# A change to a kernel

A Trainium2 kernel in Tile for eight cores. Each change is traced through the code before it is run; then its result is given, and at the end why.

## The inputs

From the reference program:

~~~python
D_MODEL = 1024
BATCH = 1
SEQ = 512
DEPTH = 2
GRID_W = 64
HEAD_DIM = 64
EPS = 1e-6
NA_HEADS = 6
NA_WIN_H = 8
NA_WIN_W = 16
A_WIDTH = NA_HEADS * HEAD_DIM
MLA_HEADS = 6
MLA_Q_RANK = 256
MLA_KV_RANK = 128
MLA_NOPE = 64
MLA_ROPE = 32
MLA_QK = MLA_NOPE + MLA_ROPE
MLA_V = 64
B_WIDTH = MLA_HEADS * MLA_V
ROPE_THETA = 10000.0
Q_BLOCK = 128
CONV_GROUPS = 4
CONV_CH = CONV_GROUPS * HEAD_DIM
CONV_W = 3
C_WIDTH = CONV_CH
D_MIX = A_WIDTH + B_WIDTH + C_WIDTH
IN_SIZES = (A_WIDTH, A_WIDTH, A_WIDTH, MLA_Q_RANK, MLA_KV_RANK, MLA_ROPE, C_WIDTH, C_WIDTH, C_WIDTH)
IN_COLS = sum(IN_SIZES)
N_EXPERTS = 16
EXPERT_FF = 1024
CAPACITY_FACTOR = 2
kernel_name = 'hybrid_natten_mla_shortconv_ec_moe'
_drawn_inputs = setup_float32
def setup_float32(seed: int = 0) -> dict:
    key = jax.random.key(0)
    ks = jax.random.split(key, 22)
    f32 = jnp.float32
    def nrm(k, shape, scale):
        return jax.random.normal(k, shape, f32) * scale
    def gain(k, shape):
        return 1.0 + 0.05 * jax.random.normal(k, shape, f32)
    res_scale = (2 * DEPTH) ** -0.5
    return {
        'x': nrm(ks[0], (BATCH, SEQ, D_MODEL), 1.0),
        'norm_mix': gain(ks[1], (DEPTH, D_MODEL)),
        'w_in': nrm(ks[2], (DEPTH, D_MODEL, IN_COLS), D_MODEL ** -0.5),
        'q_norm_a': gain(ks[3], (DEPTH, HEAD_DIM)),
        'k_norm_a': gain(ks[4], (DEPTH, HEAD_DIM)),
        'rpb': nrm(ks[5], (DEPTH, NA_HEADS, 2 * NA_WIN_H - 1, 2 * NA_WIN_W - 1), 0.1),
        'cq_norm': gain(ks[6], (DEPTH, MLA_Q_RANK)),
        'w_uq': nrm(ks[7], (DEPTH, MLA_Q_RANK, MLA_HEADS * MLA_QK), MLA_Q_RANK ** -0.5),
        'ckv_norm': gain(ks[8], (DEPTH, MLA_KV_RANK)),
        'w_ukv': nrm(ks[9], (DEPTH, MLA_KV_RANK, MLA_HEADS * (MLA_NOPE + MLA_V)), MLA_KV_RANK ** -0.5),
        'q_norm_b': gain(ks[10], (DEPTH, MLA_QK)),
        'k_norm_b': gain(ks[11], (DEPTH, MLA_QK)),
        'conv_w': nrm(ks[12], (DEPTH, CONV_W, CONV_CH), CONV_W ** -0.5),
        'out_norm': gain(ks[13], (DEPTH, D_MIX)),
        'w_out': nrm(ks[14], (DEPTH, D_MIX, D_MODEL), D_MIX ** -0.5 * res_scale),
        'norm_ffn': gain(ks[15], (DEPTH, D_MODEL)),
        'w_router': nrm(ks[16], (DEPTH, D_MODEL, N_EXPERTS), D_MODEL ** -0.5),
        'b_router': nrm(ks[17], (DEPTH, N_EXPERTS), 0.01),
        'w_gate': nrm(ks[18], (DEPTH, N_EXPERTS, D_MODEL, EXPERT_FF), D_MODEL ** -0.5),
        'w_up': nrm(ks[19], (DEPTH, N_EXPERTS, D_MODEL, EXPERT_FF), D_MODEL ** -0.5),
        'w_down': nrm(ks[20], (DEPTH, N_EXPERTS, EXPERT_FF, D_MODEL), EXPERT_FF ** -0.5),
    }
def setup_float32(seed=0):
    import zlib
    import numpy as np
    out = dict(_drawn_inputs(seed))
    spreads = {}
    factors = {'b_router': 22.387}
    for name, (base, spread) in spreads.items():
        noise = np.random.default_rng([zlib.crc32(name.encode()), seed]).standard_normal(out[name].shape)
        drawn = base * np.exp(spread * noise) if base else spread * noise
        out[name] = jnp.asarray(drawn.astype(out[name].dtype))
    for name, factor in factors.items():
        out[name] = (out[name] * factor).astype(out[name].dtype)
    return out
def setup_inputs():
    return {k: jnp.asarray(v).astype(jnp.bfloat16) for k, v in setup_float32(0).items()}
~~~

## The kernel

This version passes the check below. Parts that the changes do not touch are left out, as marked.

~~~python
import ml_dtypes
import numpy as np
import concourse.bass as bass
from concourse import mybir
F32 = mybir.dt.float32
BF = mybir.dt.bfloat16
ALU = mybir.AluOpType
AF = mybir.ActivationFunctionType
AX = mybir.AxisListType
ALL = ("core_a", "core_b", "hbm")
GROUPS = [list(range(8))]
NEG = -30000.0
EPS = 1e-6
NRING = 12
def input_shard_spec():
    s = (None, ALL, None, None)
    return {"w_gate": s, "w_up": s, "w_down": s, "conv_w": (None, None, ALL)}
def _consts():
    bfd = ml_dtypes.bfloat16
    p = np.arange(128)
    hi, lo = p // 64, p % 64
    ident = np.eye(128, dtype=np.float32)
    iota = np.broadcast_to(np.arange(64, dtype=np.float32), (128, 64))
    cl, r = lo // 8, lo % 8
    krsel = np.zeros((128, 64), np.float32)
    for i in range(32):
        krsel[i, i] = 1.0
        krsel[(i + 16) % 32, 32 + i] = 1.0
    cbf = np.concatenate([ident, iota, krsel], axis=1).astype(bfd)
    oneh = np.zeros((8, 56), np.float32)
    for rr in range(8):
        oneh[7 - rr, 24 + rr] = 1.0
    J = (lo[:, None] == lo[None, :]).astype(np.float32)
    M0 = J * (hi[:, None] == 0)
    M1 = J * (hi[:, None] == 1)
    BO = (hi[:, None] == hi[None, :]).astype(np.float32)
    I2 = (lo[:, None] == np.arange(64)[None, :]).astype(np.float32)
    R = np.arange(8)
    idx = (r[None, :64] * 64 + R[:, None] * 8 + cl[None, :64]).astype(np.float32)
    idxrow = np.broadcast_to(idx.reshape(1, 512), (128, 512))
    idxcol = idx[:, lo].T
    nn = np.where(hi == 0, 256.0, 128.0)[:, None]
    one = np.ones((128, 1))
    eps = np.concatenate([nn * EPS, np.sqrt(nn), one * EPS, one * 64 * EPS, one * 96 * EPS, one * 256 * EPS, one * 384 * EPS, one], axis=1)
    col = np.arange(32)
    kc = np.broadcast_to(np.where(col % 8 < 4, 0.5 * (4 * (col // 16) + col % 4), 0.0), (128, 32))
    cf = np.concatenate([J, eps, ident, BO, M0, M1, I2, np.ones((128, 128)), idxcol, kc], axis=1).astype(np.float32)
    inv = 10000.0 ** (-np.arange(16, dtype=np.float32) / 16)
    T = np.arange(4)[None, :] * 128 + p[:, None]
    s = (T % 8) * 64 + T // 8
    ang = s[:, :, None].astype(np.float32) * inv[None, None, :]
    co, si = np.cos(ang), np.sin(ang)
    rot = np.concatenate([co, co, -si, si], axis=2).astype(np.float32)
    c = np.arange(4)[None, :] * 16 + p[:, None] // 8
    st = np.clip(c - 8, 0, 48)
    kc = np.arange(4)[:, None] * 16 - 8 + np.arange(32)[None, :]
    ok = (kc[None] >= st[:, :, None]) & (kc[None] < st[:, :, None] + 16)
    mask = np.repeat(np.where(ok, 0.0, NEG), 8, axis=2)
    return cbf, cf, oneh.astype(bfd), rot, mask.astype(bfd), idxrow.astype(np.float32).copy()
def bc(ap, n):
    return ap.unsqueeze(len(ap.shape)).to_broadcast(list(ap.shape) + [n])
def kernel(tc, ins, outs):
    nc = tc.nc
    V, A, G, SP = nc.vector, nc.scalar, nc.gpsimd, nc.sync
    cbf_np, cf_np, oneh_np, rot_np, mask_np, idxrow_np = _consts()
    cbf_d = nc.inline_tensor(cbf_np, "cbf_c")
    cf_d = nc.inline_tensor(cf_np, "cf_c")
    oneh_d = nc.inline_tensor(oneh_np, "oneh_c")
    rot_d = nc.inline_tensor(rot_np, "rot_c")
    mask_d = nc.inline_tensor(mask_np, "mask_c")
    idxrow_d = nc.inline_tensor(idxrow_np, "idxrow_c")
    pid = nc.partition_id()
    hd = pid % 6
    def dap(name, off, dims):
        return bass.AP(ins[name], off, dims)
    def sync_dep(a, b):
        tc.add_manual_dep(a.ins, b.ins.name, mybir.DependencyInfo(mybir.DependencyClass.Sync, mybir.DependencyReason.DATA), reason="pace")
    with tc.sbuf_pool(name="sb", bufs=1) as sb, tc.sbuf_pool(name="wk", bufs=2) as wk, tc.sbuf_pool(name="f2p", bufs=4) as f2p, tc.sbuf_pool(name="rg", bufs=NRING) as rg, tc.psum_pool(name="pp", bufs=7) as pp, tc.psum_pool(name="pw", bufs=1) as pw:
        def ps(dt=F32):
            return pp.tile([128, 512 if dt == F32 else 1024], dt, name="ps", tag="ps")
        def f2(name):
            return f2p.tile([128, 512], F32, name=name, tag="f2")
        stream = []
        depth = [2]
        def wdma(out, in_):
            d = SP.dma_start(out=out, in_=in_)
            stream.append(d)
            if len(stream) > depth[0]:
                sync_dep(d, stream[-1 - depth[0]])
            return d
        ring = {}
        units = []
        for l in range(2):
            units += [("lat", l), ("na", l), ("out", l, 0), ("out", l, 1)]
            units += [(n, l, e, q) for n in ("w_gate", "w_up") for q in range(2) for e in range(2)]
            units += [("w_down", l, e, q) for q in range(2) for e in range(2)]
        nxt = [0]
        def load_unit(u):
            w = rg.tile([128, 8, 512], BF, name="ring", tag="ring")
# ... lines 100 to 108 left out
                for q in range(2):
                    ds.append(wdma(w[:, 4 * q:4 * q + 4, 0:416], src[:, 4 * q:4 * q + 4, 1152:1568]))
            elif u[0] == "na":
                src = ins["w_in"][l].rearrange("(k p) c -> p k c", p=128)
                for t in range(3):
                    ds.append(wdma(w[:, :, t * 64:t * 64 + 64], src[:, :, bass.ds(hd * 64 + t * 384, 64)]))
                for t in range(3):
                    ds.append(wdma(w[:, :, 192 + t * 32:224 + t * 32], src[:, :, bass.ds(pid * 32 + (1568 + t * 256), 32)]))
            elif u[0] == "w_down":
                src = ins["w_down"][l, u[2]].rearrange("(k p) f -> p k f", p=128)
                for dh in range(2):
                    o = dh * 512 + u[3] * 256
                    ds.append(wdma(w[:, :, dh * 256:dh * 256 + 256], src[:, :, o:o + 256]))
            else:
                src = ins[u[0]][l, u[2]].rearrange("(k p) f -> p k f", p=128)
                for q in range(2):
                    ds.append(wdma(w[:, 4 * q:4 * q + 4, :], src[:, 4 * q:4 * q + 4, u[3] * 512:u[3] * 512 + 512]))
            ring[u] = w
            return ds
        def prefetch(n, gate=None):
            for _ in range(n):
                if nxt[0] < len(units):
                    ds = load_unit(units[nxt[0]])
                    if gate is not None:
                        for d in ds[:4]:
                            sync_dep(d, gate)
                        gate = None
                    nxt[0] += 1
        A.preload_act_table_set("natural_log_exp_and_others")
        xb = sb.tile([128, 512], BF, name="xb")
        xv = ins["x"][0].rearrange("(r n c) (h f) -> n h c r f", r=8, n=8, c=8, h=2)
        cf = sb.tile([128, cf_np.shape[1]], F32, name="cf")
        grow = sb.tile([128, 2, 2, 512], BF, name="grow")
        cbf = sb.tile([128, cbf_np.shape[1]], BF, name="cbf")
        A.dma_start(out=xb[0:64, :], in_=xv[bass.ds(pid, 1), 0].squeeze(0))
        A.dma_start(out=xb[64:128, :], in_=xv[bass.ds(pid, 1), 1].squeeze(0))
        SP.dma_start(out=cf[:, 0:136], in_=cf_d[:, 0:136])
        for h in range(2):
            gd = SP.dma_start(out=grow[h * 64:(h + 1) * 64, 0], in_=dap("norm_mix", h * 512, [[0, 64], [1024, 2], [1, 512]]))
        gd = A.dma_start(out=cbf[:], in_=cbf_d[:, :])
        prm = sb.tile([32, 128], BF, name="prm")
        V.memset(prm[:], 0.0)
        prefetch(1)
        w16 = sb.tile([8, 2, 6, 248], BF, name="w16", tag="bigB")
        for l in range(2):
            SP.dma_start(out=w16[:, l], in_=dap("rpb", l * 2790, [[31, 8], [465, 6], [1, 248]]))
        oneh = sb.tile([8, 56], BF, name="oneh")
        SP.dma_start(out=oneh[:], in_=oneh_d[:, :])
        prefetch(1, gd)
        prc = sb.tile([6, 128], BF, name="prc")
        pq = sb.tile([128, 6], F32, name="pq")
        G.dma_start(out=prc[0:4, :], in_=ins["cq_norm"][:, :].rearrange("l (h p) -> (l h) p", p=128))
        G.dma_start(out=prc[4:6, :], in_=ins["ckv_norm"][:, :])
        wuq_b = sb.tile([128, 2, 2, 96], BF, name="wuq_b")
        for l in range(2):
            G.dma_start(out=wuq_b[:, l], in_=ins["w_uq"][l].rearrange("(k p) c -> p k c", p=128)[:, :, bass.ds(hd * 96, 96)])
        wukv = sb.tile([128, 2, 128], BF, name="wukv")
        G.dma_start(out=wukv[:], in_=ins["w_ukv"][:, :, bass.ds(hd * 128, 128)].rearrange("l p c -> p l c"))
        for i, nm in enumerate(("q_norm_a", "k_norm_a", "q_norm_b", "k_norm_b")):
            G.dma_start(out=prm[6 + 2 * i:8 + 2 * i, 0:96 if i > 1 else 64], in_=ins[nm][:, :])
        rot = f2("rot")
        ropg = sb.tile([128, 2, 2, 32], BF, name="ropg")
        mask = sb.tile([128, 4, 256], BF, name="mask", tag="mask")
        prg = sb.tile([12, 128], BF, name="prg")
        def mid_params(gate):
            d = A.dma_start(out=prm[14:20, 0:32], in_=ins["conv_w"][:, :, :].rearrange("l t c -> (l t) c"))
            sync_dep(d, gate)
            A.dma_start(out=prm[20:24, :], in_=dap("out_norm", 768, [[1024, 2], [128, 2], [1, 128]]))
            d = SP.dma_start(out=rot[:, 0:256].rearrange("p (b c) -> p b c", b=4), in_=rot_d[:, :, :])
            sync_dep(d, gate)
            for i, nm in enumerate(("q_norm_b", "k_norm_b")):
                SP.dma_start(out=ropg[:, i], in_=dap(nm, 64, [[0, 128], [96, 2], [1, 32]]))
            SP.dma_start(out=mask[:], in_=mask_d[:, :, :])
        brow = sb.tile([128, 2, 16], BF, name="brow")
        wr = sb.tile([128, 2, 8, 16], BF, name="wr")
        idxrow = f2("idxrow")
        def late_params():
            G.dma_start(out=cf[:, 136:], in_=cf_d[:, 136:])
            for l in range(2):
                for z in range(2):
                    G.dma_start(out=prg[6 * l:6 * l + 6, z * 64:z * 64 + 64], in_=dap("out_norm", l * 1024 + z * 384, [[64, 6], [1, 64]]))
            G.dma_start(out=brow[:], in_=dap("b_router", 0, [[0, 128], [16, 2], [1, 16]]))
            for l in range(2):
                G.dma_start(out=wr[:, l], in_=ins["w_router"][l].rearrange("(k p) e -> p k e", p=128))
            for h in range(2):
                G.dma_start(out=grow[h * 64:(h + 1) * 64, 1], in_=dap("norm_ffn", h * 512, [[0, 64], [1024, 2], [1, 512]]))
            G.dma_start(out=idxrow[:], in_=idxrow_d[:, :])
        J = cf[:, 0:128]
        neps, sqn, e1, e64, e96, e256, e384, ec1 = (cf[:, 128 + i:129 + i] for i in range(8))
        identf = cf[:, 136:264]
        BO = cf[:, 264:392]
        M = [cf[:, 392:520], cf[:, 520:648]]
        I2 = cf[:, 648:712]
        onesf = cf[:, 712:840]
        idxcol = cf[:, 840:848]
        kc = cf[:, 848:880]
        ident = cbf[:, 0:128]
        iota = cbf[:, 128:192]
        krsel = cbf[0:32, 192:256]
        x = sb.tile([128, 512], F32, name="x")
        def allgather(out_ap, in_ap, pat, key="repeat"):
            with tc.collective(replica_groups=GROUPS, shared_outs=[out_ap], sems=1) as cc:
                inc = cc.remote_dma_broadcast_einops(out_ap, in_ap, remote_sem=cc.sems[0], **{key: pat})
                cc.wait_inc(cc.sems[0], inc if isinstance(inc, int) else 16, acquire=[out_ap])
        def rsq(out, in_, bias, scale=1.0):
            A.activation(out, in_, AF.Ln, bias=bias, scale=scale)
            return A.activation(out, out, AF.Exp, scale=-0.5)
        wps = pw.tile([128, 512], F32, name="warm")
        lastpe = [None]
        hTop = [None]
        lastexp = [None]
        class PE:
            @staticmethod
            def matmul(*a, **k):
                lastpe[0] = nc.tensor.matmul(*a, **k)
                return lastpe[0]
            @staticmethod
            def transpose(*a, **k):
                lastpe[0] = nc.tensor.transpose(*a, **k)
                return lastpe[0]
        T = PE
        def warm(n, after=None):
            with tc.issue_after(lastpe[0].ins):
                for i in range(n):
                    w = nc.tensor.matmul(wps[:], lhsT=ident, rhs=grow[:, 0].rearrange("p l f -> p (l f)")[:, 0:512], start=True, stop=True)
                    if after is not None and i == 0:
                        sync_dep(w, after)
            lastpe[0] = w
        def norm(gi, l, x):
            junk = wk.tile([128, 512], BF, name="junk", tag="junk")
            ss = wk.tile([128, 2], F32, name="ss", tag="ss")
# ... lines 240 to 247 left out
            r = wk.tile([128, 1], F32, name="r", tag="r")
            rsq(r[:], p[:, 0:1], e1)
            hn = sb.tile([128, 512], BF, name="hn", tag="hn")
            V.scalar_tensor_tensor(out=hn[:], in0=x[:], scalar=r[:], in1=grow[:, gi, l, :], op0=ALU.mult, op1=ALU.mult)
            pt = ps(BF)
            for c in range(4):
                T.transpose(pt[:, c * 128:(c + 1) * 128], hn[:, c * 128:(c + 1) * 128], ident)
            hT = sb.tile([128, 4, 128], BF, name="hT", tag="hT")
            hTop[0] = V.tensor_copy(hT[:].rearrange("p c t -> p (c t)"), pt[:, 0:512])
            warm(2)
            return hn, hT
        def softmax(S, n, lsum, j):
            nm = wk.tile([128, 1], F32, name="nm", tag="nm")
            V.tensor_reduce(out=nm[:], in_=S[:, 0:n], axis=AX.X, op=ALU.max, negate=True)
            P = wk.tile([128, 512], BF, name="P", tag="P", bufs=3)
            lastexp[0] = A.activation(P[:, 0:n], S[:, 0:n], AF.Exp, bias=nm[:], accum_out=lsum[:, j:j + 1])
            return P
        X = sb.tile([128, 256], BF, name="Xc")
        V.memset(X[64:128, 0:128], 0.0)
        kTa = sb.tile([64, 640], BF, name="kTa")
        V.memset(kTa[:, 0:64], 0.0)
        V.memset(kTa[:, 576:640], 0.0)
        vx = sb.tile([128, 4, 64], BF, name="vx")
        V.memset(vx[0:64, 3], 0.0)
        V.memset(vx[64:128, 0], 0.0)
        up = sb.tile([32, 528], BF, name="up")
        V.memset(up[:, 0:1], 0.0)
        V.memset(up[:, 527:528], 0.0)
        pc = sb.tile([128, 32], F32, name="pc")
        pg = sb.tile([128, 12], F32, name="pg")
        gka = sb.tile([64, 2], F32, name="gka")
        gkb = sb.tile([96, 2], F32, name="gkb")
        gcv = sb.tile([128, 4], F32, name="gcv")
        dgw = sb.tile([32, 6, 32], BF, name="dgw")
        bob = sb.tile([128, 128], BF, name="bob")
        oneb = sb.tile([128, 128], BF, name="oneb")
        nind = sb.tile([128, 2], BF, name="nind")
        rope = sb.tile([128, 2, 2, 4, 64], F32, name="rope")
        wuq = sb.tile([128, 2, 2, 128], BF, name="wuq")
        w16t = sb.tile([8, 2, 47, 8], BF, name="w16t")
        V.memset(w16t[:], 0.0)
        biasM = sb.tile([128, 2, 4, 256], BF, name="biasM")
        tau = sb.tile([128, 8, 512], BF, name="tau")
        def derive_a():
            pt = ps(BF)
            T.transpose(pt[:, 0:6], prc[:], ident[0:6, 0:6])
            V.tensor_copy(pq[:], pt[:, 0:6])
            for l in range(2):
                for k in range(2):
                    A.activation(wuq[:, l, k, 0:96], wuq_b[:, l, k, :], AF.Copy, scale=pq[:, 2 * l + k:2 * l + k + 1])
                A.activation(wukv[:, l], wukv[:, l], AF.Copy, scale=pq[:, 4 + l:5 + l])
            wq4 = wuq[:].rearrange("p l k c -> p (l k) c")
            V.tensor_copy(wq4[:, :, 96:112], wq4[:, :, 80:96])
            V.tensor_copy(wq4[:, :, 112:128], wq4[:, :, 64:80])
        def derive_b():
            pt = ps(BF)
            T.transpose(pt[:, 0:32], prm[:], ident[0:32, 0:32])
            V.tensor_copy(pc[:], pt[:, 0:32])
            V.tensor_tensor(out=gka[:], in0=pc[0:64, 6:8], in1=pc[0:64, 8:10], op=ALU.mult)
            V.tensor_scalar(out=gka[:], in0=gka[:], scalar1=8.0, scalar2=None, op0=ALU.mult)
            V.memset(gkb[:], 96.0 ** 0.5)
            V.tensor_tensor(out=gkb[0:64, :], in0=pc[0:64, 10:12], in1=pc[0:64, 12:14], op=ALU.mult)
            V.tensor_scalar(out=gkb[0:64, :], in0=gkb[0:64, :], scalar1=96.0 ** 0.5, scalar2=None, op0=ALU.mult)
            V.tensor_scalar(out=gcv[:], in0=pc[:, 20:24], scalar1=16.0, scalar2=None, op0=ALU.mult)
            for t in range(3):
                G.tensor_tensor(out=dgw[:, t], in0=ident[0:32, 0:32], in1=pc[0:32, 14 + t:15 + t].to_broadcast([32, 32]), op=ALU.mult)
        def derive_rope(E, l):
            rv = rot[:, 0:256].rearrange("p (b c) -> p b c", b=4)
            if True:
                for i in range(2):
                    for o0, o1, i0, i1 in ((0, 32, 0, 32), (32, 48, 16, 32), (48, 64, 0, 16)):
                        E.tensor_tensor(out=rope[:, i, l, :, o0:o1], in0=rv[:, :, o0:o1], in1=ropg[:, i, l, i0:i1].unsqueeze(1).to_broadcast([128, 4, i1 - i0]), op=ALU.mult)
        def derive_c():
            pt = ps(BF)
            T.transpose(pt[:, 0:12], prg[:], ident[0:12, 0:12])
            V.tensor_scalar(out=pg[:], in0=pt[:, 0:12], scalar1=384.0 ** 0.5, scalar2=None, op0=ALU.mult)
            V.tensor_copy(bob[:], BO)
            V.memset(oneb[:], 1.0)
            for e in range(2):
                V.tensor_scalar(out=nind[:, e:e + 1], in0=M[e][:, 0:1], scalar1=0.0, scalar2=None, op0=ALU.mult)
                V.memset(nind[e * 64:e * 64 + 64, e:e + 1], -1.0)
        def derive_d():
            for t in range(3, 6):
                G.tensor_tensor(out=dgw[:, t], in0=ident[0:32, 0:32], in1=pc[0:32, 14 + t:15 + t].to_broadcast([32, 32]), op=ALU.mult)
        def derive_w(l):
            return V.tensor_copy(w16t[:, l, 8:39], w16[:, l, bass.ds(hd, 1), :].squeeze(1).rearrange("p (k o) -> p o k", k=8))
        def derive_bias(l):
            pb = ps()
            for i in range(4):
                for g in range(4):
                    c = 4 * g + i
                    T.matmul(pb[32 * g:32 * g + 32, 0:256], lhsT=oneh[:, 24 - 8 * i:56 - 8 * i], rhs=w16t[:, l, 15 - c:47 - c, :].rearrange("p o k -> p (o k)"), start=(i == 0), stop=(i == 3), tile_position=(0, 32 * g))
            return pb
        def derive_mask(l, pb, bs=range(4)):
            for b in bs:
                V.tensor_tensor(out=biasM[:, l, b], in0=mask[:, b], in1=pb[:, 0:256], op=ALU.add)
        def derive_tau():
            for R in range(8):
                V.tensor_scalar(out=tau[:, R, :], in0=idxrow[:], scalar1=idxcol[:, R:R + 1], scalar2=-1e-36, op0=ALU.is_lt, op1=ALU.mult)
        for l in range(2):
            wl, wn = ring["lat", l], ring["na", l]
            hn, hT = norm(0, l, Xp if l else xb)
            with tc.issue_after(hTop[0].ins):
                V.tensor_copy(x[:], Xp[:] if l else xb[:])
            agT = sb.tile([128, 8, 4, 128], BF, name="agT", tag="bigA")
            allgather(agT[:].rearrange("p r c t -> p r (c t)"), hT[:].rearrange("p c t -> p (c t)"), "R p f -> S p R f")
            def hk(k):
                return hT[:, k % 4, (k // 4) * 64:(k // 4) * 64 + 64]
            def ak(R, k):
                return agT[:, R, k % 4, (k // 4) * 64:(k // 4) * 64 + 64]
            if l == 0:
                mid_params(hTop[0])
# ... lines 360 to 368 left out
            st = wk.tile([128, 1], F32, name="st", tag="st")
            junk = wk.tile([128, 512], BF, name="junk", tag="junk")
# ... lines 371 to 373 left out
            rc_ = wk.tile([128, 1], F32, name="rc_", tag="rc_")
            rco = rsq(rc_[:], st[:], neps)
            V.tensor_scalar(out=X[0:64, :], in0=P3[0:64, 0:256], scalar1=rc_[0:64, :], scalar2=sqn[0:64, :], op0=ALU.mult, op1=ALU.mult)
            V.tensor_scalar(out=X[64:128, 128:256], in0=P3[64:128, 128:256], scalar1=rc_[64:128, :], scalar2=sqn[64:128, :], op0=ALU.mult, op1=ALU.mult)
            pt = ps(BF)
            for c in range(2):
                T.transpose(pt[:, c * 128:(c + 1) * 128], X[:, c * 128:(c + 1) * 128], ident)
            cT = sb.tile([128, 256], BF, name="cT", tag="cT")
            V.tensor_copy(cT[:], pt[:, 0:256])
            if l:
                warm(6)
            else:
                derive_rope(V, 0)
                derive_w(1)
                with tc.issue_after(rco.ins):
                    derive_a()
            agL = sb.tile([128, 8, 2, 128], BF, name="agL", tag="agL")
            allgather(agL[:].rearrange("p r c t -> p r (c t)"), cT[:], "R p f -> S p R f")
            PA, PV = ps(), ps()
            for b in range(4):
                for k in range(8):
                    for g in range(2):
                        m = T.matmul(PA[g * 64:g * 64 + 64, b * 128:b * 128 + 128], lhsT=ak(2 * b + g, k), rhs=wn[:, k, 0:128], start=(k == 0), stop=(k == 7))
                        if b == 2 and k == g == 0:
                            gate = m
            for b in range(4):
                for k in range(8):
                    for g in range(2):
                        T.matmul(PV[g * 64:g * 64 + 64, b * 128:b * 128 + 64], lhsT=ak(2 * b + g, k), rhs=wn[:, k, 128:192], start=(k == 0), stop=(k == 7))
            prefetch(5, gate)
            sqa = f2("sqa")
            A.activation(sqa[:], PA[:], AF.Square)
            ssa = wk.tile([128, 8], F32, name="ssa", tag="ssa")
            ssao = V.tensor_reduce(out=ssa[:], in_=sqa[:].rearrange("p (j c) -> p j c", j=8), axis=AX.X, op=ALU.add)
            ra_ = wk.tile([128, 8], F32, name="ra_", tag="ra_")
            rsq(ra_[:], ssa[:], e64)
            ah = sb.tile([128, 8, 64], BF, name="ah", tag="ah")
            aho = V.tensor_tensor(out=ah[:], in0=PA[:].rearrange("p (j c) -> p j c", j=8), in1=bc(ra_[:], 64), op=ALU.mult)
            PQ, PK = ps(), ps()
            for b in range(4):
# ... lines 414 to 422 left out
            for b in range(4):
                for i in range(2):
                    T.transpose(pta[0:64, i * 512 + b * 128:i * 512 + b * 128 + 128], ah[:, 2 * b + i, :], ident)
            qTa = sb.tile([64, 512], BF, name="qTa", tag="qTa")
            A.activation(kTa[:, 64:576], pta[0:64, 512:1024], AF.Copy, scale=gka[:, l:l + 1])
            V.tensor_copy(qTa[:], pta[0:64, 0:512])
            if l == 0:
                with tc.issue_after(ssao.ins):
                    derive_mask(0, pb0, (0, 1))
                with tc.issue_after(aho.ins):
                    derive_mask(0, pb0, (2, 3))
            SA = [ps(), ps()]
            for b in range(4):
                Sv = SA[b // 2][:, b % 2 * 256:b % 2 * 256 + 256]
                T.matmul(Sv, lhsT=ident, rhs=biasM[:, l, b, :], start=True, stop=False)
                T.matmul(Sv, lhsT=qTa[:, b * 128:b * 128 + 128], rhs=kTa[:, b * 128:b * 128 + 256], start=False, stop=True)
            PC = ps()
# ... lines 440 to 442 left out
            vN = sb.tile([128, 4, 2, 64], BF, name="vN", tag="vN")
            qk = sb.tile([128, 2, 4, 96], BF, name="qk", tag="qk")
            rp = f2("rp")
            rpv = rp[:].rearrange("p (i b c) -> p i b c", i=2, b=4)
            ssb = wk.tile([128, 8], F32, name="ssb", tag="ssb")
# ... lines 448 to 458 left out
            rb = wk.tile([128, 8], F32, name="rb", tag="rb")
# ... lines 460 to 478 left out
            qTb = sb.tile([96, 512], BF, name="qTb", tag="qTb")
            kTb = sb.tile([96, 512], BF, name="kTb", tag="kTb")
            kto = A.activation(kTb[:], ptb[1][0:96, 0:512], AF.Copy, scale=gkb[:, l:l + 1])
            nma = wk.tile([128, 4], F32, name="nma", tag="nma")
            def nmax(i, after):
                with tc.issue_after(after.ins):
                    return V.tensor_reduce(out=nma[:, 2 * i:2 * i + 2], in_=SA[i][:].rearrange("p (b k) -> p b k", b=2), axis=AX.X, op=ALU.max, negate=True)
# ... lines 486 to 496 left out
            lsum = wk.tile([128, 8], F32, name="lsum", tag="lsum")
            O = ps()
            SM = [None] * 4
            def smla(b):
                SM[b] = ps()
                T.matmul(SM[b][:, :], lhsT=qTb[:, b * 128:b * 128 + 128], rhs=kTb[:], start=True, stop=True)
# ... lines 503 to 506 left out
            for b in range(4):
                P = wk.tile([128, 256], BF, name="Pa", tag="Pa", bufs=4)
# ... lines 509 to 516 left out
            for h in range(2):
                PT = wk.tile([128, 2, 2, 128], BF, name="PTa", tag="PTa")
# ... lines 519 to 523 left out
            for b in range(4):
                PT = PTs[b // 2]
                T.matmul(O[:, b * 128:b * 128 + 64], lhsT=PT[:, b % 2, 0, :], rhs=vN[:, b, 0, :], start=True, stop=False)
                T.matmul(O[:, b * 128:b * 128 + 64], lhsT=PT[:, b % 2, 1, :], rhs=vx[:, b, :], start=False, stop=True)
            def tp(b):
                ptm = ps(BF)
                for c in range(4):
                    T.transpose(ptm[:, c * 128:(c + 1) * 128], Ps[b][:, c * 128:(c + 1) * 128], ident)
                PT = wk.tile([128, 4, 128], BF, name="PT", tag="PT")
                if b % 2:
                    A.copy(PT[:].rearrange("p c t -> p (c t)"), ptm[:, 0:512])
                else:
                    V.tensor_copy(PT[:].rearrange("p c t -> p (c t)"), ptm[:, 0:512])
                return PT
            def om(b, PT):
                for c in range(4):
                    T.matmul(O[:, b * 128 + 64:b * 128 + 128], lhsT=PT[:, c, :], rhs=vN[:, c, 1, :], start=(c == 0), stop=(c == 3))
# ... lines 541 to 543 left out
            PY = ps()
# ... lines 545 to 549 left out
            yb = sb.tile([32, 512], BF, name="yb", tag="yb")
# ... lines 551 to 556 left out
            linv = wk.tile([128, 8], F32, name="linv", tag="linv")
            V.reciprocal(out=linv[:], in_=lsum[:])
            o = sb.tile([128, 4, 128], BF, name="o", tag="o")
# ... lines 560 to 563 left out
            oT = sb.tile([128, 8, 64], BF, name="oT", tag="oT")
# ... lines 565 to 567 left out
            Y = ps()
            T.matmul(Y[:, :], lhsT=identf, rhs=x[:], start=True, stop=False, skip_group_check=True)
            def outp(lt, kk, stop):
                for dh in range(2):
                    T.matmul(Y[dh * 64:dh * 64 + 64, :], lhsT=lt, rhs=wo[dh][:, kk, :], start=False, stop=stop, skip_group_check=True)
            rcO = sb.tile([128, 8, 64], BF, name="rcO", tag="rcO")
            rcY = sb.tile([32, 8, 64], BF, name="rcY", tag="rcY")
# ... lines 575 to 579 left out
            yv = sb.tile([128, 2, 64], BF, name="yv", tag="yv")
            for j in range(4):
                V.tensor_copy(yv[32 * j:32 * j + 32, :, :], rcY[:].rearrange("p (h j) f -> p j h f", j=4)[:, j])
            sqo = wk.tile([128, 512], BF, name="junk", tag="junk")
# ... lines 584 to 588 left out
            ro = wk.tile([128, 64], F32, name="ro", tag="ro")
            rsq(ro[:], po[:, 0:64], e384)
            ysq = wk.tile([128, 2, 64], BF, name="ysq", tag="ysq")
# ... lines 592 to 595 left out
            rcv = wk.tile([128, 64], F32, name="rcv", tag="rcv")
            rsq(rcv[:], pcv[:, 0:64], e256)
            yT = sb.tile([128, 2, 64], BF, name="yT", tag="yT")
# ... lines 599 to 601 left out
            mO = sb.tile([128, 6, 64], BF, name="mO", tag="mO")
# ... lines 603 to 618 left out
            L = ps()
# ... lines 620 to 623 left out
            lg = wk.tile([128, 16], F32, name="lg", tag="lg")
            V.tensor_tensor(out=lg[:], in0=L[:, 0:16], in1=brow[:, l, :], op=ALU.add)
            nm = wk.tile([128, 1], F32, name="nm", tag="nm")
            V.tensor_reduce(out=nm[:], in_=lg[:], axis=AX.X, op=ALU.max, negate=True)
            ex = wk.tile([128, 8, 2], F32, name="ex", tag="ex")
            es = wk.tile([128, 1], F32, name="es", tag="es")
            A.activation(ex[:].rearrange("p s e -> p (s e)"), lg[:], AF.Exp, bias=nm[:], accum_out=es[:])
            rs = wk.tile([128, 1], F32, name="rs", tag="rs")
            V.reciprocal(out=rs[:], in_=es[:])
            affp = sb.tile([128, 8], F32, name="affp", tag="affp")
            for e in range(2):
                gate = V.tensor_scalar(out=affp[e * 64:e * 64 + 64, :], in0=ex[e * 64:e * 64 + 64, :, e], scalar1=rs[e * 64:e * 64 + 64, :], scalar2=None, op0=ALU.mult)
            acol = sb.tile([128, 8], F32, name="acol", tag="acol")
            agH = sb.tile([128, 8, 512], BF, name="agH", tag="bigB")
# ... lines 638 to 651 left out
            rk = sb.tile([128, 2, 8], F32, name="rk", tag="rk")
            G.tensor_copy(rk[:, :, 4:8], acol[:].rearrange("p (h r) -> p h r", h=2))
            D = ps()
            T.matmul(D[:, 0:32], lhsT=onesf, rhs=kc, start=True, stop=False, skip_group_check=True)
            Ds = sb.tile([128, 2, 2, 8], F32, name="Ds", tag="Ds")
            Sm = sb.tile([128, 8, 2, 64], BF, name="Sm", tag="Sm")
            def onehot(r0, r1):
                h = r0 // 4
                V.tensor_tensor(out=Sm[:, r0:r1], in0=iota.unsqueeze(1).unsqueeze(1).to_broadcast([128, r1 - r0, 2, 64]), in1=bc(Ds[:, h, :, r0 % 4:(r1 - 1) % 4 + 1].rearrange("p e r -> p r e"), 64), op=ALU.is_equal)
            def colsums(R, S0, S1):
                for S in range(S0, S1):
                    for d in range(2):
                        T.matmul(D[d * 64:d * 64 + 64, 0:32].rearrange("p (h e r) -> p h e r", h=2, e=2)[:, S // 4, :, S % 4], lhsT=cmp[:, (S - R) * 64:(S - R) * 64 + 64], rhs=nind[:], start=False, stop=False, skip_group_check=True)
            for R in range(8):
                n = 512 - 64 * R
                cmp = wk.tile([128, 512], BF, name="P", tag="P", bufs=3)
# ... lines 668 to 670 left out
                if R % 4 == 3:
# ... lines 672 to 674 left out
                    if h == 0:
                        A.copy(Ds[:, h].rearrange("p e r -> p (e r)"), D[:, h * 16:h * 16 + 16])
                        sd = sb.tile([128, 2, 2, 64], BF, name="sd", tag="sd")
# ... lines 678 to 688 left out
            abf = sb.tile([128, 8, 2], BF, name="abf", tag="abf")
            G.tensor_copy(abf[:].rearrange("p (h r) e -> p h e r", h=2), Ds[:, :, :, 4:8])
            xsT = sb.tile([128, 8, 128], BF, name="xsT", tag="xsT")
# ... lines 692 to 703 left out
            for c in range(2):
                A.copy(xsT[:, 2 * c:2 * c + 2, :].rearrange("p c t -> p (c t)"), Gp[0][:, 256 * c:256 * c + 256])
                V.tensor_copy(xsT[:, 4 + 2 * c:6 + 2 * c, :].rearrange("p c t -> p (c t)"), Gp[1][:, 256 * c:256 * c + 256])
            STm = sb.tile([128, 8, 64], BF, name="STm", tag="STm")
            A.copy(STm[:].rearrange("p r t -> p (r t)"), pt[:, 0:512])
            gc = sb.tile([128, 1], F32, name="gc", tag="gc")
            for e in range(2):
                V.tensor_scalar(out=gc[e * 64:e * 64 + 64, :], in0=gp[e * 64:e * 64 + 64, e:e + 1], scalar1=1.0, scalar2=None, op0=ALU.mult)
            Hgu = {}
            def ffn(nm_, q, i0, i1):
                if i0 == 0:
                    Hgu[nm_, q] = ps()
                H = Hgu[nm_, q]
                for i in range(i0, i1):
                    k = (0, 1, 4, 5, 2, 3, 6, 7)[i]
                    for e in range(2):
                        T.matmul(H[e * 64:e * 64 + 64, :], lhsT=xsT[:, k, e * 64:e * 64 + 64], rhs=ring[nm_, l, e, q][:, k, :], start=(i == 0), stop=(i == 7))
            for q in range(2):
                ffn("w_gate", q, 0, 8)
            ffn("w_up", 0, 0, 8)
            ffn("w_up", 1, 0, 6)
            hg = [wk.tile([128, 512], BF, name="hg", tag="PT") for q in range(2)]
            def silu(q):
                sg, vv = f2("sg"), f2("vv")
                A.activation(sg[:], Hgu["w_gate", q][:], AF.Exp, scale=-1.0)
                A.activation(sg[:], sg[:], AF.Ln, bias=ec1)
                A.activation(sg[:], sg[:], AF.Exp, scale=-1.0)
                V.tensor_tensor(out=vv[:], in0=sg[:], in1=Hgu["w_gate", q][:], op=ALU.mult)
                vvs.append(vv)
            vvs = []
            silu(0)
            V.tensor_tensor(out=hg[0][:], in0=vvs[0][:], in1=Hgu["w_up", 0][:], op=ALU.mult)
            silu(1)
            hTe = [sb.tile([128, 4, 128], BF, name="hTe", tag=t) for t in ("o", "oT")]
            Yp = [ps(), ps()]
            pth = ps(BF)
            def hidT(q):
                for c in range(4):
                    T.transpose(pth[:, q * 512 + c * 128:q * 512 + c * 128 + 128], hg[q][:, c * 128:c * 128 + 128], ident)
                V.tensor_copy(hTe[q][:].rearrange("p c t -> p (c t)"), pth[:, q * 512:q * 512 + 512])
            def down(a, f0, f1):
                for f in range(f0, f1):
                    for e in range(2):
                        T.matmul(Yp[a][e * 64:e * 64 + 64, :], lhsT=hTe[f // 4][:, f % 4, e * 64:e * 64 + 64], rhs=ring["w_down", l, e, a][:, f, :], start=(f == 0), stop=(f == 7))
            hidT(0)
            ffn("w_up", 1, 6, 8)
            V.tensor_tensor(out=hg[1][:], in0=vvs[1][:], in1=Hgu["w_up", 1][:], op=ALU.mult)
            down(0, 0, 4)
            hidT(1)
            down(0, 4, 8)
            ysg = sb.tile([128, 2, 512], BF, name="ysg", tag="ysg")
            cs = sb.tile([128, 2, 8, 256], BF, name="cs", tag="bigA")
            rc = sb.tile([128, 2, 8, 256], BF, name="rc", tag="bigB")
            def combine(a):
                for S2 in range(4):
                    C = ps()
                    for S in (2 * S2, 2 * S2 + 1):
                        for dh in range(2):
                            T.matmul(C[dh * 64:dh * 64 + 64, S % 2 * 256:S % 2 * 256 + 256], lhsT=STm[:, S, :], rhs=ysg[:, a, dh * 256:dh * 256 + 256], start=True, stop=True)
                    dst = cs[:, a, 2 * S2:2 * S2 + 2, :].rearrange("p s f -> p (s f)")
                    last = ((V.tensor_copy, V.tensor_copy, A.copy, A.copy) if a == 0 else (V.tensor_copy, A.copy, A.copy, V.tensor_copy))[S2](dst, C[:, :])
                return last
            def gated(a):
                A.activation(ysg[:, a], Yp[a][:, :], AF.Copy, scale=gc[:])
            gated(0)
            down(1, 0, 8)
            gated(1)
            combine(0)
            last = combine(1)
            if l == 0:
                prefetch(1, last)
                with tc.issue_after(last.ins):
                    derive_mask(1, derive_bias(1))
            with tc.collective(replica_groups=GROUPS, shared_outs=[rc[:]], sems=2) as cc:
                inc = [cc.remote_dma_broadcast_einops(rc[:, a], cs[:, a], remote_sem=cc.sems[a], rearrange="R p S f -> S p R f") for a in range(2)]
                for a in range(2):
                    cc.wait_inc(cc.sems[a], inc[a], acquire=[rc[:, a]])
            Xp = ps()
            T.matmul(Xp[:, :], lhsT=identf, rhs=x[:], start=True, stop=False, skip_group_check=True)
            warm(4, last)
            for a in range(2):
                o = slice(a * 256, a * 256 + 256)
                for R in range(8):
                    m = T.matmul(Xp[:, o], lhsT=ident, rhs=rc[:, a, R, :], start=False, stop=(R == 7), skip_group_check=True)
                if l:
                    (V.tensor_copy if a else A.copy)(xb[:, o], Xp[:, o])
            if l == 0:
                warm(3)
        fin = sb.tile([64, 8, 2, 512], BF, name="fin", tag="bigA")
        with tc.collective(replica_groups=GROUPS, shared_outs=[fin[:]], sems=2) as cc:
            inc = [0, 0]
            for a in range(2):
                for h in range(2):
                    inc[a] += cc.remote_dma_broadcast_einops(fin[:, :, h, a * 256:a * 256 + 256], xb[h * 64:h * 64 + 64, a * 256:a * 256 + 256], remote_sem=cc.sems[a], repeat="R p f -> S p R f")
            for a in range(2):
                cc.wait_inc(cc.sems[a], inc[a], acquire=[fin[:, :, :, a * 256:a * 256 + 256]])
        ov = outs[0][0].rearrange("(r n c) f -> n c r f", r=8, n=8, c=8)
        for n in range(8):
            (SP, A, G)[n % 3].dma_start(out=ov[n], in_=fin[:, n].rearrange("p h f -> p (h f)"))
~~~

## The check

Each version is built for the chip and then run in the instruction-level simulator with its race detector on. The run must end, and the outputs must be finite and agree with the reference within bounds. A version can fail by a data race, a semaphore race, a deadlock, NaN or inf, wrong values, a read of memory that it has not written, or a refusal by the build. The simulator fills memory that was never written with NaN and refuses most reads of bytes that still belong to an earlier tile. Tile gives a tile its slot at its first write; tiles of one tag take their slots in the order in which the code first writes them, while other ready work may be reordered; a deadlock over slots is found when the kernel is built. The race detector takes semaphore waits and drains, with what follows from them, as order. Queue order serves between TensorE's matmuls and transposes, except in the row-tile case below; on another engine it does not order a compute instruction's write after an earlier compute instruction's read, whatever the distance. It also counts as data races, when nothing orders them, two engines on one PSUM bank and 32-partition quadrant, reads included; two matmuls from different row tiles of one tiling mode into one bank and quadrant; and two Pool instructions in which different Q7 cores both read or both write the same 16 partitions, the cores being counted from each operand's start partition. A wait on an engine's compute instruction covers its earlier compute instructions. Most reads of SBUF or PSUM bytes last written under another tensor's name are refused, padding included.

## Change 1, to the kernel above

~~~diff
--- before.py
+++ after.py
@@ -31,20 +31,15 @@
     for rr in range(8):
         oneh[7 - rr, 24 + rr] = 1.0
     J = (lo[:, None] == lo[None, :]).astype(np.float32)
-    M0 = J * (hi[:, None] == 0)
-    M1 = J * (hi[:, None] == 1)
-    BO = (hi[:, None] == hi[None, :]).astype(np.float32)
-    I2 = (lo[:, None] == np.arange(64)[None, :]).astype(np.float32)
     R = np.arange(8)
     idx = (r[None, :64] * 64 + R[:, None] * 8 + cl[None, :64]).astype(np.float32)
-    idxrow = np.broadcast_to(idx.reshape(1, 512), (128, 512))
     idxcol = idx[:, lo].T
     nn = np.where(hi == 0, 256.0, 128.0)[:, None]
     one = np.ones((128, 1))
     eps = np.concatenate([nn * EPS, np.sqrt(nn), one * EPS, one * 64 * EPS, one * 96 * EPS, one * 256 * EPS, one * 384 * EPS, one], axis=1)
     col = np.arange(32)
     kc = np.broadcast_to(np.where(col % 8 < 4, 0.5 * (4 * (col // 16) + col % 4), 0.0), (128, 32))
-    cf = np.concatenate([J, eps, ident, BO, M0, M1, I2, np.ones((128, 128)), idxcol, kc], axis=1).astype(np.float32)
+    cf = np.concatenate([J, eps, idxcol, kc], axis=1).astype(np.float32)
     inv = 10000.0 ** (-np.arange(16, dtype=np.float32) / 16)
     T = np.arange(4)[None, :] * 128 + p[:, None]
     s = (T % 8) * 64 + T // 8
@@ -55,20 +50,19 @@
     st = np.clip(c - 8, 0, 48)
     kc = np.arange(4)[:, None] * 16 - 8 + np.arange(32)[None, :]
     ok = (kc[None] >= st[:, :, None]) & (kc[None] < st[:, :, None] + 16)
-    mask = np.repeat(np.where(ok, 0.0, NEG), 8, axis=2)
-    return cbf, cf, oneh.astype(bfd), rot, mask.astype(bfd), idxrow.astype(np.float32).copy()
+    mask = np.where(ok, 0.0, NEG)
+    return cbf, cf, oneh.astype(bfd), rot, mask.astype(bfd)
 def bc(ap, n):
     return ap.unsqueeze(len(ap.shape)).to_broadcast(list(ap.shape) + [n])
 def kernel(tc, ins, outs):
     nc = tc.nc
     V, A, G, SP = nc.vector, nc.scalar, nc.gpsimd, nc.sync
-    cbf_np, cf_np, oneh_np, rot_np, mask_np, idxrow_np = _consts()
+    cbf_np, cf_np, oneh_np, rot_np, mask_np = _consts()
     cbf_d = nc.inline_tensor(cbf_np, "cbf_c")
     cf_d = nc.inline_tensor(cf_np, "cf_c")
     oneh_d = nc.inline_tensor(oneh_np, "oneh_c")
     rot_d = nc.inline_tensor(rot_np, "rot_c")
     mask_d = nc.inline_tensor(mask_np, "mask_c")
-    idxrow_d = nc.inline_tensor(idxrow_np, "idxrow_c")
     pid = nc.partition_id()
     hd = pid % 6
     def dap(name, off, dims):
@@ -112,8 +106,10 @@
                 src = ins["w_in"][l].rearrange("(k p) c -> p k c", p=128)
                 for t in range(3):
                     ds.append(wdma(w[:, :, t * 64:t * 64 + 64], src[:, :, bass.ds(hd * 64 + t * 384, 64)]))
+                depth[0] = 3
                 for t in range(3):
                     ds.append(wdma(w[:, :, 192 + t * 32:224 + t * 32], src[:, :, bass.ds(pid * 32 + (1568 + t * 256), 32)]))
+                depth[0] = 2
             elif u[0] == "w_down":
                 src = ins["w_down"][l, u[2]].rearrange("(k p) f -> p k f", p=128)
                 for dh in range(2):
@@ -142,7 +138,7 @@
         cbf = sb.tile([128, cbf_np.shape[1]], BF, name="cbf")
         A.dma_start(out=xb[0:64, :], in_=xv[bass.ds(pid, 1), 0].squeeze(0))
         A.dma_start(out=xb[64:128, :], in_=xv[bass.ds(pid, 1), 1].squeeze(0))
-        SP.dma_start(out=cf[:, 0:136], in_=cf_d[:, 0:136])
+        SP.dma_start(out=cf[:], in_=cf_d[:, :])
         for h in range(2):
             gd = SP.dma_start(out=grow[h * 64:(h + 1) * 64, 0], in_=dap("norm_mix", h * 512, [[0, 64], [1024, 2], [1, 512]]))
         gd = A.dma_start(out=cbf[:], in_=cbf_d[:, :])
@@ -168,7 +164,7 @@
             G.dma_start(out=prm[6 + 2 * i:8 + 2 * i, 0:96 if i > 1 else 64], in_=ins[nm][:, :])
         rot = f2("rot")
         ropg = sb.tile([128, 2, 2, 32], BF, name="ropg")
-        mask = sb.tile([128, 4, 256], BF, name="mask", tag="mask")
+        mask = sb.tile([128, 4, 32], BF, name="mask", tag="mask")
         prg = sb.tile([12, 128], BF, name="prg")
         def mid_params(gate):
             d = A.dma_start(out=prm[14:20, 0:32], in_=ins["conv_w"][:, :, :].rearrange("l t c -> (l t) c"))
@@ -183,7 +179,10 @@
         wr = sb.tile([128, 2, 8, 16], BF, name="wr")
         idxrow = f2("idxrow")
         def late_params():
-            G.dma_start(out=cf[:, 136:], in_=cf_d[:, 136:])
+            G.tensor_copy(identf, ident)
+            G.tensor_tensor(out=I2, in0=ident[:, 0:64], in1=ident[:, 64:128], op=ALU.add)
+            for e in range(2):
+                G.tensor_copy(M[e][e * 64:e * 64 + 64, :], J[e * 64:e * 64 + 64, :])
             for l in range(2):
                 for z in range(2):
                     G.dma_start(out=prg[6 * l:6 * l + 6, z * 64:z * 64 + 64], in_=dap("out_norm", l * 1024 + z * 384, [[64, 6], [1, 64]]))
@@ -192,19 +191,23 @@
                 G.dma_start(out=wr[:, l], in_=ins["w_router"][l].rearrange("(k p) e -> p k e", p=128))
             for h in range(2):
                 G.dma_start(out=grow[h * 64:(h + 1) * 64, 1], in_=dap("norm_ffn", h * 512, [[0, 64], [1024, 2], [1, 512]]))
-            G.dma_start(out=idxrow[:], in_=idxrow_d[:, :])
         J = cf[:, 0:128]
         neps, sqn, e1, e64, e96, e256, e384, ec1 = (cf[:, 128 + i:129 + i] for i in range(8))
-        identf = cf[:, 136:264]
-        BO = cf[:, 264:392]
-        M = [cf[:, 392:520], cf[:, 520:648]]
-        I2 = cf[:, 648:712]
-        onesf = cf[:, 712:840]
-        idxcol = cf[:, 840:848]
-        kc = cf[:, 848:880]
+        idxcol = cf[:, 136:144]
+        kc = cf[:, 144:176]
         ident = cbf[:, 0:128]
         iota = cbf[:, 128:192]
         krsel = cbf[0:32, 192:256]
+        cg = sb.tile([128, 704], F32, name="cg")
+        identf = cg[:, 0:128]
+        BO = cg[:, 128:256]
+        M = [cg[:, 256:384], cg[:, 384:512]]
+        I2 = cg[:, 512:576]
+        onesf = cg[:, 576:704]
+        V.memset(cg[:, 128:512], 0.0)
+        V.memset(onesf, 1.0)
+        for h in range(2):
+            V.memset(BO[h * 64:h * 64 + 64, h * 64:h * 64 + 64], 1.0)
         x = sb.tile([128, 512], F32, name="x")
         def allgather(out_ap, in_ap, pat, key="repeat"):
             with tc.collective(replica_groups=GROUPS, shared_outs=[out_ap], sems=1) as cc:
@@ -282,6 +285,12 @@
         bob = sb.tile([128, 128], BF, name="bob")
         oneb = sb.tile([128, 128], BF, name="oneb")
         nind = sb.tile([128, 2], BF, name="nind")
+        V.memset(oneb[:], 1.0)
+        V.memset(bob[:], 0.0)
+        V.memset(nind[:], 0.0)
+        for h in range(2):
+            V.memset(bob[h * 64:h * 64 + 64, h * 64:h * 64 + 64], 1.0)
+            V.memset(nind[h * 64:h * 64 + 64, h:h + 1], -1.0)
         rope = sb.tile([128, 2, 2, 4, 64], F32, name="rope")
         wuq = sb.tile([128, 2, 2, 128], BF, name="wuq")
         w16t = sb.tile([8, 2, 47, 8], BF, name="w16t")
@@ -321,11 +330,6 @@
             pt = ps(BF)
             T.transpose(pt[:, 0:12], prg[:], ident[0:12, 0:12])
             V.tensor_scalar(out=pg[:], in0=pt[:, 0:12], scalar1=384.0 ** 0.5, scalar2=None, op0=ALU.mult)
-            V.tensor_copy(bob[:], BO)
-            V.memset(oneb[:], 1.0)
-            for e in range(2):
-                V.tensor_scalar(out=nind[:, e:e + 1], in0=M[e][:, 0:1], scalar1=0.0, scalar2=None, op0=ALU.mult)
-                V.memset(nind[e * 64:e * 64 + 64, e:e + 1], -1.0)
         def derive_d():
             for t in range(3, 6):
                 G.tensor_tensor(out=dgw[:, t], in0=ident[0:32, 0:32], in1=pc[0:32, 14 + t:15 + t].to_broadcast([32, 32]), op=ALU.mult)
@@ -340,8 +344,9 @@
             return pb
         def derive_mask(l, pb, bs=range(4)):
             for b in bs:
-                V.tensor_tensor(out=biasM[:, l, b], in0=mask[:, b], in1=pb[:, 0:256], op=ALU.add)
+                V.tensor_tensor(out=biasM[:, l, b].rearrange("p (k r) -> p k r", r=8), in0=bc(mask[:, b], 8), in1=pb[:, 0:256].rearrange("p (k r) -> p k r", r=8), op=ALU.add)
         def derive_tau():
+            V.scalar_tensor_tensor(out=idxrow[:].rearrange("p (c r) -> p c r", r=8), in0=iota[:, 0:8].unsqueeze(1).to_broadcast([128, 64, 8]), scalar=64.0, in1=bc(iota, 8), op0=ALU.mult, op1=ALU.add)
             for R in range(8):
                 V.tensor_scalar(out=tau[:, R, :], in0=idxrow[:], scalar1=idxcol[:, R:R + 1], scalar2=-1e-36, op0=ALU.is_lt, op1=ALU.mult)
         for l in range(2):
@@ -400,7 +405,10 @@
                 for k in range(8):
                     for g in range(2):
                         T.matmul(PV[g * 64:g * 64 + 64, b * 128:b * 128 + 64], lhsT=ak(2 * b + g, k), rhs=wn[:, k, 128:192], start=(k == 0), stop=(k == 7))
-            prefetch(5, gate)
+            depth[0] = 3
+            prefetch(2, gate)
+            depth[0] = 2
+            prefetch(3)
             sqa = f2("sqa")
             A.activation(sqa[:], PA[:], AF.Square)
             ssa = wk.tile([128, 8], F32, name="ssa", tag="ssa")
@@ -744,13 +752,14 @@
             def down(a, f0, f1):
                 for f in range(f0, f1):
                     for e in range(2):
-                        T.matmul(Yp[a][e * 64:e * 64 + 64, :], lhsT=hTe[f // 4][:, f % 4, e * 64:e * 64 + 64], rhs=ring["w_down", l, e, a][:, f, :], start=(f == 0), stop=(f == 7))
+                        m = T.matmul(Yp[a][e * 64:e * 64 + 64, :], lhsT=hTe[f // 4][:, f % 4, e * 64:e * 64 + 64], rhs=ring["w_down", l, e, a][:, f, :], start=(f == 0), stop=(f == 7))
+                return m
             hidT(0)
             ffn("w_up", 1, 6, 8)
             V.tensor_tensor(out=hg[1][:], in0=vvs[1][:], in1=Hgu["w_up", 1][:], op=ALU.mult)
             down(0, 0, 4)
             hidT(1)
-            down(0, 4, 8)
+            dl = down(0, 4, 8)
             ysg = sb.tile([128, 2, 512], BF, name="ysg", tag="ysg")
             cs = sb.tile([128, 2, 8, 256], BF, name="cs", tag="bigA")
             rc = sb.tile([128, 2, 8, 256], BF, name="rc", tag="bigB")
@@ -766,7 +775,8 @@
             def gated(a):
                 A.activation(ysg[:, a], Yp[a][:, :], AF.Copy, scale=gc[:])
             gated(0)
-            down(1, 0, 8)
+            with tc.issue_after(dl.ins):
+                down(1, 0, 8)
             gated(1)
             combine(0)
             last = combine(1)
~~~

### Trace

1. Hunks in order.
- `_consts`: `cf` becomes J, eps, idxcol, kc; `mask` loses its repeat by 8; `idxrow` is dropped.
- `load_unit`, unit "na": `depth[0]` is 3 for three DMAs, then 2.
- `cf` arrives in one SP DMA; the `mask` tile becomes [128,4,32].
- `late_params`: two DMAs go, and four Pool instructions write identf, I2, M[0], M[1].
- New tile `cg` [128,704] F32, with V memsets.
- `oneb`, `bob`, `nind` are set early by V; their lines leave `derive_c`.
- `derive_mask` broadcasts mask; `derive_tau` builds `idxrow` (tag "f2").
- `prefetch(5, gate)` becomes 2 at depth 3, then 3.
- `down` returns a matmul; `down(1, 0, 8)` is traced under `issue_after(dl.ins)`.

2. `cf` offsets. Widths are 128 + 8 + 8 + 32 = 176. J is 0:128, eps 128:136, `idxcol = cf[:, 136:144]`, `kc = cf[:, 144:176]`. All agree, and `cf[:]` from `cf_d[:, :]` covers every column before any read.

3. Space. `cf` falls by 704 × 4 = 2816 bytes per partition and `cg` adds 2816. `mask` falls from 2048 to 256 bytes. The sum goes down.

4. Mask values. `np.repeat(..., 8, axis=2)` put entry k at columns 8k to 8k+7. The new operand `bc(mask[:, b], 8)` is [128,32,8] and the output is viewed as "p (k r) -> p k r" with r=8. Column 0 reads k=0, column 100 reads k=12, column 255 reads k=31. The operand from PSUM is still only `pb`, so VectorE has one PSUM input as the Trainium skill's page "PSUM — Partial Sum Buffer" demands. The mask DMA is [128,4,32] on both sides.

5. `idxrow` values. Old: position R*64+t held (t%8)*64 + R*8 + t//8. With position i, i%8 = t%8 and i//8 = R*8 + t//8, so the value is (i%8)*64 + i//8. New: `in0=iota[:, 0:8]` gives r, times 64.0, plus `bc(iota, 8)` giving c. At i=0 both give 0; at i=77 both give 5*64+9 = 329; at i=511 both give 7*64+63 = 511. Inputs 0 to 63 are exact in bf16, and the output is F32. Both SBUF inputs start at partition 0.

6. Does the later first write of `idxrow` jam tag "f2" (4 slots)? Visible layer-0 tiles before `silu` are rot, sqa, rp, idxrow: four tiles for four slots. The call sites of `late_params` and `derive_tau` are left out; on the printed lines no release is needed among these four.

7. `cg` contents. `V.memset(cg[:, 128:512], 0.0)` clears BO and both M blocks. BO then gets ones in 0:64 × 0:64 and 64:128 × 64:128, which equals hi==hi. `V.memset(onesf, 1.0)` covers 576:704. identf (0:128) and I2 (512:576) are written whole by Pool. M[e] receives rows e*64 to e*64+63 of J; the other rows stay 0, as `J * (hi == e)` was. I2 is `ident[:, 0:64] + ident[:, 64:128]`: row 5 has its one at column 5, row 69 at column 5. Values agree, and all bytes lie under the name `cg`. The old DMA of these columns sat in the same `late_params`, so no reader moved before the writer.

8. Are the four Pool instructions safe beside each other? In queue order:
- `G.tensor_copy(identf, ident)`: partitions 0 to 127, start 0, core k on 16k to 16k+15.
- `G.tensor_tensor(out=I2, ...)`: the same mapping.
- `G.tensor_copy(M[0][0:64], J[0:64])`: start 0, cores 0 to 3 on 0 to 63.
- `G.tensor_copy(M[1][64:128], J[64:128])`: start 64. The check counts cores from each operand's start partition, so core 0 serves 64–79, core 1 80–95, core 2 96–111, core 3 112–127.

For partitions 64–79, I2 is read and written by core 4 while M[1] is read and written by core 0. The check counts two Pool instructions in which different Q7 cores both read or both write the same 16 partitions as a data race. Since it names read against read, and leaves read against write to the usual rules, it is about the partitions and not about overlapping bytes; disjoint columns of `cg` do not excuse it.

9. Does any wait order I2 before M[1]? The Trainium skill's "GPSIMD Engine Reference" says that consecutive Pool instructions are no barrier between cores: a core begins instruction N+1 when its own share of N is done. M[1] reads J, which comes from the `cf` DMA, and overwrites zeros from `V.memset(cg[:, 128:512], 0.0)`; those waits name SP's DMA and VectorE. I2 reads `ident` (ACT's DMA) and writes columns 512:576, disjoint from M[1] at 384:512. There is no RAW, WAR or WAW edge between I2 and M[1], nor between identf and M[1], so no semaphore wait from Pool to Pool follows from the data. M[0] is half-height, so core 0 may leave it while core 4 is still in I2. The pair stays unordered.

10. Other Pool neighbours: visible ones such as `dgw` (0:32) and `rk` (128 rows) start at partition 0 and keep the native mapping, so they clash only with M[1]. No other printed Pool operand starts at 64. Whether the builder adds an edge for this rule is not shown.

11. `oneb`, `bob`, `nind`: memset to 1, to 0 with blocks of 1, and to 0 with -1 in rows e*64 up at column e. Identical to the removed lines, written earlier, all on VectorE.

12. Pacing. At depth 3 a weight DMA waits on `stream[-4]`, at depth 2 on `stream[-3]`; both are earlier entries, so no cycle arises. Ring slots and completion waits per tile are unchanged. Only the throttle loosens. The body of `load_unit` is partly left out.

13. `issue_after(dl.ins)` puts edges from the last matmul of `down(0, 4, 8)` to those of `down(1, 0, 8)`. That matmul needs `hTe` and w_down for a=0, nothing from a=1; `gated(0)` waits on nothing from Yp[1]. No cycle.

14. Weighing: values, space, slots and pacing hold. The one suspect is `G.tensor_copy(M[e][e * 64:e * 64 + 64, :], J[e * 64:e * 64 + 64, :])` at e=1, whose shifted cores touch partitions 64–127 behind full-height Pool work with no wait. The forecast is a data race, with doubt left only over an edge the builder might add by itself or a wait from unrelated scheduling.

Verdict before the run: it fails with a data race (chance of passing: 37 in 100).

### Result

The version passed the check.

## Why change 1 passed

A near version was refused by the build:

~~~text
ValueError: I-611: Engine Pool is invalid for TensorScalarPtr instruction. Must be DVE. A scalar_tensor_tensor runs only on the Vector engine (DVE), and the compiler refuses the program. Use nc.vector.scalar_tensor_tensor
~~~

From that version to this one:

~~~diff
--- before.py
+++ after.py
@@ -184,5 +184,4 @@
             for e in range(2):
                 G.tensor_copy(M[e][e * 64:e * 64 + 64, :], J[e * 64:e * 64 + 64, :])
-            G.scalar_tensor_tensor(out=idxrow[:].rearrange("p (c r) -> p c r", r=8), in0=iota[:, 0:8].unsqueeze(1).to_broadcast([128, 64, 8]), scalar=64.0, in1=bc(iota, 8), op0=ALU.mult, op1=ALU.add)
             for l in range(2):
                 for z in range(2):
@@ -348,4 +347,5 @@
                 V.tensor_tensor(out=biasM[:, l, b].rearrange("p (k r) -> p k r", r=8), in0=bc(mask[:, b], 8), in1=pb[:, 0:256].rearrange("p (k r) -> p k r", r=8), op=ALU.add)
         def derive_tau():
+            V.scalar_tensor_tensor(out=idxrow[:].rearrange("p (c r) -> p c r", r=8), in0=iota[:, 0:8].unsqueeze(1).to_broadcast([128, 64, 8]), scalar=64.0, in1=bc(iota, 8), op0=ALU.mult, op1=ALU.add)
             for R in range(8):
                 V.tensor_scalar(out=tau[:, R, :], in0=idxrow[:], scalar1=idxcol[:, R:R + 1], scalar2=-1e-36, op0=ALU.is_lt, op1=ALU.mult)
~~~

The version passed. The place that a run shows breaking is the new producer of `idxrow`. The near version issued `G.scalar_tensor_tensor(out=idxrow[:]...` in `late_params`, and the build refused it with I-611, "Engine Pool is invalid for TensorScalarPtr instruction. Must be DVE." The deciding rule comes from that message: a scalar_tensor_tensor runs only on the Vector engine.

Here hunk 1 drops the Pool line. Hunk 2 opens `derive_tau` with `V.scalar_tensor_tensor(out=idxrow[:]...`, so the instruction is legal and `idxrow` is written before the eight `V.tensor_scalar` reads. Its values match the old table: position i holds (i%8)*64 + i//8, giving 0, 329 and 511 at i = 0, 77 and 511.

The other exposed place is `G.tensor_copy(M[e][e * 64:e * 64 + 64, :], J[e * 64:e * 64 + 64, :])` at e=1. Counted from start partition 64, core 0 serves 64–79, where core 4 served the I2 addition. The bytes are disjoint, so no result value passes between the two. No race was reported; what ordered the pair is not shown. The hazard of two cores on the same 16 partitions is real on trn2, and this simulator pass does not clear it for a chip: not run there.

The trace in hindsight. Step 9 claimed more than the code shows: "The pair stays unordered." It derived waits only from RAW, WAR and WAW edges between tiles and took that as all Tile would emit. Step 10 then conceded that an edge added for the Pool-core rule "is not shown", yet step 14 forecast a race, and none was reported. Step 10 also lets `dgw` clash with M[1], although partitions 0–31 and 64–127 have nothing in common; of the two it names, only `rk` reaches M[1]'s partitions. The core counting in step 8 is right: start 64 puts core 0 on 64–79. The printed code gives no data edge between I2 and M[1], but it could not settle by itself whether the two are ordered; step 14 named that doubt and still forecast a failure.

Step 5 checked the values of `idxrow` and the start partitions of its inputs, but never the legality of the instruction on its engine, which is where the near version failed. The line itself, `V.scalar_tensor_tensor`, shows the engine.

The recounted numbers hold: 176 columns in `cf`, 2816 bytes moved to `cg`, `mask` from 2048 to 256 bytes, and `stream[-4]` against `stream[-3]`. No second fault was named.

To carry over. When a constant's DMA is replaced by on-chip computation, check that each new instruction exists on the engine chosen for it: scalar_tensor_tensor is refused on Pool. A missing data edge between two Pool instructions is not proof that the builder leaves them unordered.
